# A change to a kernel

A Trainium2 kernel in raw Bass. Each change is traced through the code before it is run; then its result is given, and at the end why.

## The inputs

From the reference program:

~~~python
D_MODEL = 1024
BATCH = 1
SEQ = 256
DEPTH = 2
N_A = DEPTH // 2
N_B = DEPTH - N_A
LRU_WIDTH = D_MODEL
LRU_HEADS = 8
LRU_BLOCK = LRU_WIDTH // LRU_HEADS
LRU_CONV = 4
LRU_C = 8.0
N_HEADS = 8
HEAD_DIM = D_MODEL // N_HEADS
Q_BLOCK = 128
D_FF = 3 * D_MODEL
FFN_CONV = 3
DN_ALPHA = (2 * DEPTH) ** 0.25
DN_BETA = (8 * DEPTH) ** -0.25
LN_EPS = 1e-5
GRID_W = 64
CTX_LEN = 256
A_GROUPS = 4
A_GROUP_DIM = 128
A_WIDTH = A_GROUPS * A_GROUP_DIM
B_WIDTH = 512
CONV_WIDTH = 31
CONV_PAD = (CONV_WIDTH - 1) // 2
AB_IN = A_WIDTH + 2 * B_WIDTH
AB_MIX = A_WIDTH + B_WIDTH
C_HEADS = 4
C_KV_HEADS = 2
C_GROUP = C_HEADS // C_KV_HEADS
C_HEAD_DIM = 128
C_WIDTH = C_HEADS * C_HEAD_DIM
C_KV_WIDTH = C_KV_HEADS * C_HEAD_DIM
D_HEADS = 4
D_NOPE = 128
D_ROPE = 64
D_V = 128
Q_LORA = 384
KV_LORA = 256
D_WIDTH = D_HEADS * D_V
CD_IN = C_WIDTH + 2 * C_KV_WIDTH + Q_LORA + KV_LORA + D_ROPE
CD_MIX = C_WIDTH + D_WIDTH
ROPE_THETA = 10000.0
N_GROUPS = 4
EXPERTS_PER_GROUP = 8
TOP_K = 2
def setup_inputs(seed=0):
    out = dict(first_inputs(seed))
    for name, value in second_inputs(seed + 1).items():
        if name != "x":
            out[name + "_2"] = value
    return out
def setup_inputs(seed=0):
    import zlib
    import numpy as np
    out = dict(_drawn_inputs(seed))
    spreads = {}
    factors = {'lru_b_in': 3.617,
     'lru_conv_b': 4.266,
     'lru_b_gates': 8.0,
     'lru_b_out': 6.014,
     'ffn_conv_b': 6.565,
     'ctx_2': 3.014,
     'norm_mix_g_2': 3.889,
     'conv_b_2': 7.22,
     'conv_norm_g_2': 5.1,
     'q_norm_g_2': 8.0,
     'k_norm_g_2': 8.0,
     'cq_norm_g_2': 8.0,
     'ckv_norm_g_2': 8.0,
     'router_grp_b_2': 8.0,
     'router_exp_b_2': 5.64}
    for name, (base, spread) in spreads.items():
        noise = np.random.default_rng([zlib.crc32(name.encode()), seed]).standard_normal(out[name].shape)
        drawn = base * np.exp(spread * noise) if base else spread * noise
        out[name] = __import__('jax').numpy.asarray(drawn.astype(out[name].dtype))
    for name, factor in factors.items():
        out[name] = (out[name] * factor).astype(out[name].dtype)
    return out
~~~

## The kernel

This version passes the check below. Parts that the changes do not touch are left out, as marked.

~~~python
from contextlib import ExitStack
import numpy as np
import concourse.bass as bass
from concourse import mybir
ALU = mybir.AluOpType
ACT = mybir.ActivationFunctionType
AX = mybir.AxisListType
F32 = mybir.dt.float32
BF16 = mybir.dt.bfloat16
I32 = mybir.dt.int32
ds = bass.ds
P = 128
D = 1024
KT = D // P
S = 256
N2 = 2 * S
NH = 8
FF = 3 * D
# ... lines 19 to 26 stand in the diff
RMS_EPS = 1e-6
NE = 32
B = 64
NTOK = [2 * S, S]
NBLK = [2 * (((2 * n + NE * B) // B + 1) // 2) for n in NTOK]
CAUSAL = S + P
# ... lines 33 to 39 left out
STATIC, HEAVY, LIGHT = 4, 96, 32
LN_MEAN, LN_STD, LN_VAR = (0, 0, 0, 4), (2, 2, 2, 6), (3, 3, 3, 5)
VEC = {}
# ... lines 43 to 49 left out
]:
    VEC[_name] = _at
    _at += _cols
NVEC = _at
TAB = {}
_at = 0
# ... lines 56 to 62 stand in the diff
    _at += _cols
NTAB = _at
def places():
    order, base, room = [], [], []
    for turn in range(NE // 2):
        mixed = turn in MIXED
# ... lines 69 to 74 left out
def tables():
    t = np.zeros((P, NTAB), np.float32)
    p = np.arange(P)
    put = lambda name, a: t.__setitem__((slice(0, a.shape[0]), slice(TAB[name], TAB[name] + a.shape[1])), a)
# ... lines 79 to 87 left out
    both = lambda a: a.reshape(2, P, S).transpose(1, 0, 2).reshape(P, 2 * S)
# ... lines 89 to 91 left out
    for name, dim in (("c", 128), ("d", 64)):
# ... lines 93 to 97 left out
        put("cos_" + name, np.tile(cos, (P // dim, 1)))
        put("sin_" + name, np.tile(sin, (P // dim, 1)))
    k = np.arange(S).reshape(2, P).T
    mask = (k[:, :, None] < l[None, None, :]).astype(np.float64)
    put("mask", np.concatenate([mask[:, 0, :], mask[:, 1, P:]], 1))
    h = p % 64
# ... lines 104 to 110 stand in the diff
    key = e + (e < STATIC) * (e * 2.0 ** 15 - 2.0 ** 18)
    put("key", np.concatenate([np.tile(key, (NE, 1)), key[:, None]], 1))
    order, base, room = places()
    put("order", np.concatenate([np.tile(order, (NE, 1)), order[:, None]], 1).astype(np.float64))
    put("room", np.stack([base, room], 1).astype(np.float64))
    half = P * np.arange(4 * PAIRS)[None, :] + (2 * (p % B) + p // B)[:, None]
# ... lines 117 to 120 left out
class Chain:
    def __init__(self, eng, sem):
        self.eng, self.sem, self.n, self.turn, self.per, self.start = eng, sem, 0, None, 0, 0
    def mark(self, ins):
        self.n += 1
        ins.then_inc(self.sem, 1)
        return self.n
    def wait(self, n):
        if self.turn is None:
            self.eng.wait_ge(self.sem, n)
        else:
            self.eng.wait_ge(self.sem, self.turn * self.per + n)
    def __call__(self, ins):
        self.wait(self.mark(ins))
    def loop(self, turn, per):
        self.turn, self.per, self.start = turn, per, self.n
    def end_loop(self, turns=None):
        assert self.n - self.start == self.per, (self.n - self.start, self.per)
        self.turn = None
        if turns is not None:
            self.n = self.start + self.per * turns
def build(nc, a):
    ctx = ExitStack()
    with ctx:
        def sb(name, shape, dt=F32):
            return ctx.enter_context(nc.sbuf_tensor(name, shape, dt))
        def sem(name):
            return ctx.enter_context(nc.semaphore(name))
# ... lines 149 to 151 left out
        X = sb("X", [P, KT, N2])
        H, S3 = (ring[:, MSLOTS + j, :].rearrange("p (k n) -> p k n", k=KT) for j in range(2))
        S1 = sb("S1", [P, KT, N2])
        S2 = sb("S2", [P, KT, N2])
        vec = sb("vec", [P, NVEC])
        tab = sb("tab", [P, NTAB])
        std = sb("std", [P, 2, N2])
        modv = sb("modv", [P, 2, 48, 2])
# ... lines 160 to 170 left out
        T = ctx.enter_context(nc.psum_tensor("T", [P, 8, 512], F32))
        def tabv(name, n, off=0, rows=P):
            return tab[0:rows, TAB[name] + off:TAB[name] + off + n]
        def vc(name, i=0, n=1):
            return vec[:, VEC[name] + i:VEC[name] + i + n]
        ident, ones = tabv("ident", P), tabv("ones", P)
        def flat(t):
            return t[:, :, :].rearrange("p a n -> p (a n)")
        def part(t, off, *dims):
            n = int(np.prod(dims))
            v = flat(t)[:, off:off + n]
            if len(dims) == 2:
                return v.rearrange("p (a b) -> p a b", a=dims[0])
            if len(dims) == 3:
                return v.rearrange("p (a b c) -> p a b c", a=dims[0], b=dims[1])
            return v
# ... lines 187 to 191 left out
        chunks, c0 = [], {}
        slot_of, nth, prev, _users = [], [], [], {}
        def add(name, sources, slots):
            c0[name] = len(chunks)
            for src, s_ in zip(sources, slots, strict=True):
                c = len(chunks)
                chunks.append(src)
                slot_of.append(s_)
                users = _users.setdefault(s_, [])
                prev.append(users[-1] if users else None)
# ... lines 202 to 208 stand in the diff
        add("ffn0", [None] * 5 * NJ, ffn_slots(0, 2))
        add("kqv", [cols(a["kv_w"], 0, CH), cols(a["attn_w_q"], 0, CH), cols(a["kv_w"], CH, CH),
                    cols(a["attn_w_q"], CH, CH), cols(a["kv_w"], 2 * CH, CH), cols(a["kv_w"], 3 * CH, CH)],
            (0, 1, 2, 3, 4, 5))
        add("attn_out", [cols(a["attn_w_out"], CH * i, CH) for i in range(2)], (0, 1))
# ... lines 214 to 225 left out
        w_landed = sems("w_landed", SLOTS)
# ... lines 227 to 237 left out
        def bank(u, n=2 * S):
# ... lines 239 to 277 left out
        s_const, s_tab, s_late, s_zero = sem("s_const"), sem("s_tab"), sem("s_late"), sem("s_zero")
        s_x, s_first = sems("s_x", 4), sems("s_first", 4)
        s_cs = sem("s_cs")
        s_sp = sem("s_sp")
        xbr_ready, a_ready = sem("xbr_ready"), sem("a_ready")
        m2_ready, mult_ready, hy_ready = sem("m2_ready"), sem("mult_ready"), sem("hy_ready")
        ln_src, ln_mean, ln_xc, ln_sq, ln_var = sem("ln_src"), sem("ln_mean"), sem("ln_xc"), sem("ln_sq"), sem("ln_var")
        ln_std, ln_nrm, x_ready = sem("ln_std"), sem("ln_nrm"), sem("x_ready")
# ... lines 286 to 292 stand in the diff
        u_zero, x_gate = sem("u_zero"), sem("x_gate")
        n_sq, n_ms, n_std, n_nrm, h_ready = sem("n_sq"), sem("n_ms"), sem("n_std"), sem("n_nrm"), sem("h_ready")
        ln_rs, ln_bc, n_rs, n_bc = sem("ln_rs"), sem("ln_bc"), sem("n_rs"), sem("n_bc")
        yc_ready, yn_ready, yb_ready = sem("yc_ready"), sem("yn_ready"), sem("yb_ready")
        act_own, dve_own = sem("act_own"), sem("dve_own")
        s_out = sem("s_out")
        r = {k: sem(k) for k in (
# ... lines 300 to 303 left out
        cd_sq, cd_qk, cd_n, cd_rot = sem("cd_sq"), sem("cd_qk"), sem("cd_n"), sem("cd_rot")
        so_m, so_n = sem("so_m"), sem("so_n")
        spare_landed = sem("spare_landed")
        sc_done = (32 * PAIRS, 16 * (N_MIX + 1), 16 * (N_WIDE + 1))
        LATE, LATE_N = max(NBLK) + 2, max(NBLK) // 2 - 2 * PAIRS
        early_read, early_came = sem("early_read"), sems("early_came", 5)
# ... lines 310 to 317 left out
        def turn_of_layer(i, t0, l):
            return i if l == 0 else nc.s_assert_within(i - t0, 0, NBLK[l] // 2 - 1, skip_runtime_bounds_check_because=
                                                       "the loop runs from t0 over at most that many turns")
        ybr, xp, xbr, gi, gr, av = (part(S1, 0, 8, S), part(S1, 2048, 8, S), part(S2, 0, 8, S),
                                    part(S2, 2048, 8, S), part(S3, 0, 8, S), part(S3, 2048, 8, S))
        m2, uu, hs = part(H, 0, 8, S), part(H, 2048, 8, S), part(S1, 2048, 8, S)
# ... lines 324 to 330 stand in the diff
                                                (part(S1, 0, 2, 512), 2)) for h in range(n)]
        Hx, Hc = part(H, 0, 8, S), part(H, 2048, 8, S)
        rs_ctx = std[:, 0, S:N2]
        U = part(S2, 0, 4, 2, S + 2 * PADC)
        fa = part(H, 0, 4, 4, 256)
# ... lines 336 to 351 left out
        def spare(c):
            if c == 0:
                return X[:, :, S:N2]
            return tab[:, TAB["dft_d"]:TAB["dft_d"] + 2 * D].rearrange("p (k n) -> p k n", n=S)
        part_home = (tabv("cos_l", D).rearrange("p (f n) -> p f n", f=1), part(S2, 2048, 2, D))
        TT = [NTOK[l] // P for l in range(2)]
        nsq0 = [0, 4, 6, 10, 14, 18]
# ... lines 359 to 375 stand in the diff
            def static(c):
                if prev[c] is not None:
                    released(prev[c])
                src = chunks[c]
                k, n = src.shape[1], src.shape[2]
                sp_.dma_start(slot(c, k, n), src).then_inc(w_landed[slot_of[c]], 16)
            def ffn(l):
                base = c0[f"ffn{l}"]
                up, down, mw = a["ffn_w_up"][l], a["ffn_w_down"][l], a["mod_w"][l]
# ... lines 385 to 410 stand in the diff
                    src = weights[2][l][ds(e, 1)].rearrange("e (c p a) n -> p (e c) a n", c=2, p=P)
                    c = f0 // 2
                    sp_.dma_start(out, src[:, c, f0 - 2 * c:f1 - 2 * c, :]).then_inc(sem_, 16)
                def load(m, w, at=None, sem_=None):
                    if m % 3 == 2:
                        src, dst_ = w.rearrange("e (c p a) n -> p (e c) (a n)", c=2, p=P), mslot(m, 2, 2 * D)
                    else:
                        src, dst_ = w.rearrange("e (p k) n -> p (e k n)", p=P), ring[:, m if at is None else at, :]
                    sp_.dma_start(dst_, src).then_inc(r["landed"][m] if sem_ is None else sem_, 16)
                even, odd = r["a_even"][2 * l:2 * l + 2], r["a_odd"][2 * l:2 * l + 2]
                for m in (3, 4, 5, 2, 0, 1):
                    if l == 0 and m == 0:
                        u = u0["dft2"] + 3
                        sp_.wait_ge(full[u % 4], u // 4 + 1)
                        load_parts(0, 1, 2, part_home[0], part_landed[0])
                    if l == 1 and m == 0:
                        sp_.wait_ge(cd_rot, 2)
# ... lines 428 to 432 left out
                    load(m, weights[m % 3][l][m // 3:m // 3 + 1], sem_=even[m] if m < 2 else None)
                t0 = first_turn(sp_, l)
                if l == 1:
                    u = so_u["a", 15]
                    sp_.wait_ge(full[u % 4], u // 4 + 1)
                    load_parts(0, 2, 3, part_home[1], part_landed[1])
                for j, u in ((1, (u0["out_ab"] + 7, so_u["c", 15])[l]), (0, u0[f"rows{l}"] + 2 * TT[l] - 1)):
                    sp_.wait_ge(full[u % 4], u // 4 + 1)
# ... lines 441 to 444 left out
                def gate_up(i, e):
                    sp_.wait_ge(r["m_full"], 2 * i + 2)
# ... lines 447 to 467 left out
                def turn(i, at, sems_, first_down=0, parts=(False, False), refill=True, ahead=None, nth_part=None):
                    if refill:
                        gate_up_at(expert_of(i + 1, 0), at, sems_)
                    a0, b0 = expert_of(i, 0), expert_of(i, 1)
                    if nth_part is not None:
                        refill_in_parts(nth_part, b0, 3, r["landed"][3:5], 2 * i + 2)
                    else:
                        gate_up(i, b0)
                    if parts[0]:
                        down_rest(i, 0, a0)
                    elif first_down is not None:
                        down(i, 0, a0 if first_down == 0 else expert_of(i + 1, 0))
                    if ahead is not None:
                        refill_in_parts(ahead, expert_of(i + 2, 0), *((MSLOTS, odd) if ahead == 2 else (0, even)), 2 * i + 3)
                    if parts[1]:
                        down_rest(i, 1, b0)
                    else:
                        down(i, 1, b0)
                def late_turn(i):
                    a0, b0 = expert_of(i, 0), expert_of(i, 1)
# ... lines 488 to 541 left out
        def _(pe):
            def landed(c):
                pe.wait_ge(w_landed[slot_of[c]], 16 * nth[c])
            def dense(c, n_tiles, rhs, u, width, k_tiles=KT, n=CH, m0=0, ready=None, each=None):
                w = slot(c, k_tiles, n)
                per = 512 // width
# ... lines 548 to 594 left out
            def layer_norm(i):
# ... lines 596 to 602 left out
                if i % 2 == 0:
                    for b in range(4):
                        ins = pe.matmul(T[:, 4 + b, :], zb[:, 0:P], zb[:, :], start=True, stop=False,
                                        skip_group_check=True)
                    if i == 0:
                        ins.then_inc(g_used, 2)
# ... lines 609 to 615 left out
            def ffn(l):
                base = c0[f"ffn{l}"]
                with pe.Fori(0, NJ // 2) as i:
                    for p in range(2):
                        ca, cb, cd = (base + 5 * p + j for j in (0, 1, 4))
                        wa, wb, wd = slot(ca), slot(cb), slot(cd, MJ, D)
                        def up(m):
                            pe.wait_ge(f_conv, i * 8 + (4 * p + 24 * l + m + 1))
                            for h, w in ((0, wa), (1, wb)):
                                for k in range(KT):
                                    if p == 0 and m == 0 and h == 0:
# ... lines 627 to 633 stand in the diff
                                ins = pe.matmul(T[:, 4 + d // 2, (d % 2) * S:(d % 2 + 1) * S], wd[:, m, d * P:(d + 1) * P],
                                                gT[:, m % 2, :], start=False, stop=False, skip_group_check=True)
                            ins.then_inc(g_used, 1)
                        pe.wait_ge(w_landed[slot_of[ca]], i * 16 + 16 * nth[ca])
                        pe.wait_ge(w_landed[slot_of[cb]], i * 16 + 16 * nth[cb])
                        up(0)
                        up(1)
                        pe.wait_ge(w_landed[slot_of[cd]], i * 32 + 16 * nth[cd])
                        down(0)
                        up(2)
# ... lines 644 to 663 stand in the diff
                        pe.wait_ge(n_sq, nsq0[r] + k // 2 + 1)
                    ins = quarter_sums(sq[:, off + k, 0:n], n, k == 0, k == k_tiles - 1)
                ins.then_inc(n_ms, 1)
# ... lines 667 to 674 left out
            def route(l):
# ... lines 676 to 702 left out
                pe.matmul(bank(u)[:, 0:tt * NE], tabv("before", P), rt[:, 0:tt * NE], start=True, stop=False,
                          skip_group_check=True)
# ... lines 705 to 821 left out
                def turn(i, at, sems_, nth_, at1, sems1, nth1, elsewhere=False, homes=(0, 0), late=False, first=False,
                         down_early=False, came=(None, None), next_in_parts=False):
                    turn_hidden(i, 0)
                    if first:
                        up(i, 1, at1, sems1, nth1, in_parts=True)
                    turn_tokens(i + 1)
                    if not first:
                        up(i, 1, at1, sems1, nth1, in_parts=not late, came=came[0])
                    down(i, 0, elsewhere, homes[0])
                    turn_hidden(i, 1)
                    if down_early:
                        down(i, 1, home=homes[1])
                    if not late:
                        up(i + 1, 0, at, sems_, nth_, in_parts=next_in_parts, came=came[1])
                    if not down_early:
                        down(i, 1, home=homes[1])
                    if late:
                        up(i + 1, 0, at, sems_, nth_)
# ... lines 840 to 955 left out
            for what, h in att_order:
# ... lines 957 to 983 left out
                elif what == "b":
# ... lines 985 to 987 left out
                    ins = pe.matmul(bank(u)[:, S:CAUSAL], tabv("suffix", P), ll[:, S:CAUSAL], start=True, stop=True,
                                    skip_group_check=True)
                else:
                    ww = zw_at[h]
                    pe.matmul(bank(u, S), vv[:, 0, h * P:(h + 1) * P], ww[:, 0:S], start=True, stop=False,
                              skip_group_check=True)
# ... lines 994 to 1002 left out
            ffn(1)
            c, ua = c0["in_ab"], u0["in_ab"]
            GATE, VALUE, FOURIER = 0, 1, 2
# ... lines 1006 to 1013 stand in the diff
                    ins = pe.matmul(pair(ua + unit)[:, i, :], slot(c + j)[:, k, m * P:(m + 1) * P], src[:, k, :],
                                    start=(k == 0), stop=(k == KT - 1))
                if i == 1:
                    ins.then_inc(full[(ua + unit) % 4], 1)
# ... lines 1018 to 1224 left out
        def _(act):
# ... lines 1226 to 1232 left out
            def ln_root(i):
                act.wait_ge(ln_var, i + 1)
                A(std[:, 0, 0:S // 4], T[:, LN_VAR[i], 0:S // 4], ACT.Sqrt, scale=1.0 / D, bias=LN_EPS).then_inc(ln_std, 1)
            def ln_bias(i):
                for k in range(KT):
                    act.wait_ge(ln_nrm, 8 * i + k + 1)
                    A(x1[:, k, :], lns[:, k, :], ACT_F, bias=vc("ln_b", 8 * i + k)).then_inc(x_ready, 1)
# ... lines 1240 to 1243 left out
            def ffn(l):
                nc.scalar.preload_act_table(ACT.Gelu_apprx_tanh)
                with act.Fori(0, NJ // 2) as i:
                    for t, m in ((t, t % 4) for t in range(8)):
                        for h in range(2):
                            cw = 3 * 48 * l + 2 * 48 + 24 * h + t
# ... lines 1250 to 1264 stand in the diff
                        wait(2 * j + 1)
                    A(sq[:, off + 2 * j:off + 2 * j + 2, 0:n], src[:, 2 * j:2 * j + 2, 0:n],
                      ACT.Square).then_inc(n_sq, 1)
            def norm_root(r, k_tiles=KT, n=N2):
                act.wait_ge(n_ms, r + 1)
                A(std[:, 0, 0:n // 4], T[:, 7, 0:n // 4], ACT.Sqrt, scale=1.0 / (k_tiles * P), bias=RMS_EPS).then_inc(n_std, 1)
            def norm_shift(shift, n=N2, out=H):
                l, w, q = shift
                for k in range(KT):
                    act.wait_ge(n_nrm, 8 * q + k + 1)
                    for v in range(n // S):
                        ins = A(out[:, k, v * S:(v + 1) * S], out[:, k, v * S:(v + 1) * S], ACT_F,
                                bias=modv[:, l, 24 * w + k, v:v + 1])
                    ins.then_inc(h_ready, 1)
            def norm(r, src, k_tiles=KT, n=N2, sq=S1, off=0, wait=None, shift=None, table=None):
                nc.scalar.preload_act_table(ACT.Sqrt)
                norm_squares(r, src, k_tiles, n, sq, off, wait)
# ... lines 1282 to 1366 left out
                def turn(q):
                    gate(t0 + q, 1)
                    hand_over(q, 0)
                    gate_next(q, False)
                    hand_over(q, 1)
# ... lines 1372 to 1570 left out
            norm(4, X, n=S, wait=lambda k: read(act, u0["out_cd"] + k // 2), shift=(1, 1, 3), table=ACT.Exp)
            route(1)
            experts(1)
            norm(5, X, n=S, sq=S2, wait=lambda k: read(act, u0["comb1"] + k // 2))
        @block.vector
        def _(dve):
            own = Chain(dve, dve_own)
            V = nc.vector
            STT = V.scalar_tensor_tensor
# ... lines 1580 to 1599 left out
            def ffn(l):
                base = c0[f"ffn{l}"]
                if l == 0:
                    dve.sem_inc(f_conv, 2)
                    dve.sem_inc(g_ready, 2)
# ... lines 1605 to 1616 stand in the diff
                        else:
# ... lines 1618 to 1675 stand in the diff
                        in1=T[:, 4 + k // 2, (k % 2) * S:(k % 2 + 1) * S], op0=ALU.mult, op1=ALU.add)\
                        .then_inc(ln_src, 1)
            def norm_rs(r, n=N2):
# ... lines 1679 to 1697 left out
            def rows(l, turn, n):
                step = 4 // TT[l]
                for t in range(TT[l]):
                    oh = onehot[:, t, :]
                    V.tensor_scalar(oh, tabv("iota", P), rel[:, t:t + 1], None, ALU.is_equal)\
                        .then_inc(r["oh_own"], step)
                    dve.wait_ge(r["oh_own"], (0 if turn is None else turn * 5) + (n + step * (t + 1)))
# ... lines 1705 to 1713 left out
            def route(l):
# ... lines 1715 to 1726 left out
                iota = lambda w: tab[:, TAB["iota"]:TAB["iota"] + w].unsqueeze(1).to_broadcast([P, tt, w])
# ... lines 1728 to 1764 left out
                n1 = own.mark(V.tensor_scalar(kcol, bank(u + 1)[0:NE, NE:NE + 1], float(NE), tabv("key", 1, NE, NE),
                                              ALU.mult, ALU.add))
# ... lines 1767 to 1840 left out
                own.mark(V.tensor_scalar(to[:, 0:m], held[:, 0:m], tabv("row_at", 1), float(2 ** 20), ALU.is_le, ALU.mult))
# ... lines 1842 to 1876 left out
                    own(V.tensor_scalar(late, tab[:, TAB["iota"]:TAB["iota"] + nx], 2.0, rt[:, 816 + NE - 1:816 + NE],
                                        ALU.mult, ALU.is_lt))
# ... lines 1879 to 1948 left out
                    own(V.tensor_scalar(onehot[:, t, :], tabv("iota", P), rel[:, t:t + 1], rt[:, 740 + t:741 + t],
                                        ALU.is_equal, ALU.mult))
                    own(V.tensor_scalar(other, tabv("iota", P), rel[:, 4 + t:5 + t], rt[:, 744 + t:745 + t],
                                        ALU.is_equal, ALU.mult))
# ... lines 1953 to 1956 left out
            def combine(l):
# ... lines 1958 to 1965 left out
                for v in range(tt // 2):
                    for j in range(4):
                        u = u0[f"comb{l}"] + 4 * v + j
                        got(dve, u)
                        for i in range(2):
                            k = 2 * j + i
                            ins = STT(out=X[:, k, v * S:(v + 1) * S], in0=pair(u)[:, i, :],
                                      scalar=modv[:, l, 40 + k, v:v + 1], in1=X[:, k, v * S:(v + 1) * S],
# ... lines 1974 to 1979 stand in the diff
            dve.wait_ge(s_sp, 2)
            e, t_, t2, q_ = sp[:, 1, :], sp[:, 2, :], sp[:, 3, :], sp[:, 4, :]
# ... lines 1982 to 1996 left out
            for k in range(8):
                read(dve, u0["lru_x"] + k // 2)
                cw = lambda t: vc("lru_conv_w", 8 * t + k)
# ... lines 2000 to 2028 left out
            ffn(0)
            layer_norm(1)
            def scales(l):
                for q in range(2 * l, 2 * l + 2):
                    w = q % 2
# ... lines 2034 to 2040 stand in the diff
            for k in range(KT):
                STT(out=Hc[:, k, :], in0=X[:, k, S:N2], scalar=gsv[:, 0, k, 1:2], in1=rs_ctx, op0=ALU.mult,
                    op1=ALU.mult).then_inc(c_nrm, 1)
            dve.wait_ge(s_tab, 16)
            mask = tabv("mask", CAUSAL)
            for what, h in att_order:
# ... lines 2047 to 2059 left out
                elif what == "b":
# ... lines 2061 to 2066 left out
                    V.tensor_tensor(zw_at[h], zw_at[h], mask, ALU.mult).then_inc(at_w, 1)
# ... lines 2068 to 2071 left out
            ua = u0["in_ab"]
            last = {}
# ... lines 2074 to 2085 left out
            def taps(m, t, v0, v1):
                y = S3[:, m, :].rearrange("p (a n) -> p a n", a=2)[:, v0:v1, :]
                w = vc("conv_w", 4 * t + m)
                if t == 0:
                    ins = V.tensor_scalar(y, U[:, m, v0:v1, 0:S], w, vc("conv_b", m), ALU.mult, ALU.add)
                else:
                    own.wait(last[m, v0])
                    ins = STT(out=y, in0=U[:, m, v0:v1, t:t + S], scalar=w, in1=y, op0=ALU.mult, op1=ALU.add)
                if t == CONV - 1 and v0 == 0:
                    ins.then_inc(yc_ready, 1)
                else:
                    last[m, v0] = own.mark(ins)
            ctx_taps = [(m, t, 1, 2) for t in range(CONV) for m in range(2)]
            gated_ctx(0)
            for tap in ctx_taps[0:10]:
                taps(*tap)
            norm_rs(0, n=S)
# ... lines 2103 to 2109 stand in the diff
                taps(*tap)
            for m in range(2):
                gated_x(m)
# ... lines 2113 to 2288 left out
    vec = _np.concatenate([tiles(v) for v in (
        g["lru_b_in"], g["lru_conv_w"], g["lru_conv_b"],
        g["lru_b_gates"].reshape(8, 2, 128).transpose(1, 0, 2), g["lru_a_param"], g["lru_b_out"],
        g["ffn_conv_w"], g["ffn_conv_b"], g["ln_g"], g["ln_b"], g["c_2"], g["c_ctx_2"], g["mod_b_2"],
        g["norm_mix_g_2"], g["norm_ffn_g_2"], g["conv_w_2"], g["conv_b_2"], g["conv_norm_g_2"],
        g["q_norm_g_2"], g["k_norm_g_2"], g["cq_norm_g_2"], g["ckv_norm_g_2"], g["final_norm_g_2"])], 1)
# ... lines 2295 to 2313 left out
~~~

## The check

Each version is built for the chip and then run in the instruction-level simulator with its race detector on. The run must end, and the outputs must be finite and agree with the reference within bounds. A version can fail by a data race, a semaphore race, a deadlock, NaN or inf, wrong values, a read of memory that it has not written, or a refusal by the build. The simulator fills memory that was never written with NaN and refuses most reads of bytes that still belong to an earlier tile.

## Change 1, to the kernel above

~~~diff
--- before.py
+++ after.py
@@ -19,8 +19,9 @@
 CH = 512
 NJ = FF // CH
 MJ = CH // P
-SLOTS = 6
+SLOTS = 8
 MSLOTS = 6
+MOD_SLOT = 7
 PAIRS = 7
 ALPHA = (2 * 2) ** 0.25
 LN_EPS = 1e-5
@@ -56,7 +57,7 @@
 for _name, _cols in [
     ("ident", 128), ("suffix", 128), ("before", 128), ("ones", 128), ("swap", 128), ("dft_d", 256),
     ("cos_l", 512), ("sin_l", 512), ("cos_c", 256), ("sin_c", 256), ("cos_d", 256), ("sin_d", 256),
-    ("mask", CAUSAL), ("iota", 128), ("thresh", 8), ("row_at", 3), ("fold", 128), ("fold_swap", 128), ("pick", 33),
+    ("mask", CAUSAL), ("iota", 128), ("thresh", 8), ("row_at", 3), ("fold", 128), ("fold_swap", 128), ("fold_strip", 32),
     ("key", NE + 1), ("order", NE + 1), ("room", 2), ("home", 4 * PAIRS + 2 * N_MIX),
 ]:
     TAB[_name] = _at
@@ -104,7 +105,7 @@
     put("fold", (h[:, None] == h[None, :]).astype(np.float64))
     put("fold_swap", (h[:, None] == (h[None, :] ^ 1)).astype(np.float64))
     put("iota", np.tile(p, (P, 1)).astype(np.float64))
-    put("pick", np.tile(np.arange(33) == 1, (P, 1)).astype(np.float64))
+    put("fold_strip", (p[:, None] % 32 == np.arange(32)[None, :]).astype(np.float64))
     put("thresh", np.tile(np.arange(8) * B, (P, 1)).astype(np.float64))
     put("row_at", np.stack([p % B, B + p % LIGHT, p % LIGHT], 1).astype(np.float64))
     e = np.arange(NE)
@@ -202,7 +203,7 @@
                 users.append(c)
                 nth.append(len(users))
         def ffn_slots(a0, a1):
-            return [x for j in range(NJ) for x in ((a0, a1)[j % 2], (a0, a1)[j % 2] + 1, 4, 4, 5)]
+            return [x for j in range(NJ) for x in ((a0, a1)[j % 2], (a0, a1)[j % 2] + 1, 4, MOD_SLOT, 5)]
         add("lru_in", [cols(a["lru_w_in"], CH * i, CH) for i in (2, 3, 0, 1)], (0, 1, 2, 3))
         add("gates", [a["lru_w_gates"].rearrange("n p g -> p n g")], (4,))
         add("lru_out", [cols(a["lru_w_out"], CH * i, CH) for i in range(2)], (5, 3))
@@ -286,7 +287,7 @@
         f_full, f_id, f_conv, f_gelu = sem("f_full"), sem("f_id"), sem("f_conv"), sem("f_gelu")
         g_ready, g_used = sem("g_ready"), sem("g_used")
         mod_acc_ready, mod_sum, mod_out = sem("mod_acc_ready"), sem("mod_sum"), sem("mod_out")
-        mod_row, mod_turned = sem("mod_row"), sem("mod_turned")
+        f_gate, mod_red = sem("f_gate"), sem("mod_red")
         at_ln, at_l, at_e, at_w0, at_w = sem("at_ln"), sem("at_l"), sem("at_e"), sem("at_w0"), sem("at_w")
         gs_ready = sem("gs_ready")
         c_sq, c_ms, c_std, c_nrm, c_ready = sem("c_sq"), sem("c_ms"), sem("c_std"), sem("c_nrm"), sem("c_ready")
@@ -324,7 +325,8 @@
         hy, lo = part(S3, 0, 8, S), part(S2, 2048, 8, S)
         lns, lxc, lsq = part(H, 0, 8, S), part(S3, 2048, 8, S), part(S3, 0, 8, S)
         hab, gT = part(S1, 0, 2, 2, S), part(S1, 1024, 2, S)
-        macc, mrow = part(S1, 1536, 2, 2, CH), part(S1, 3584, CH)
+        macc, mred = part(S1, 1536, 2, 2, CH), part(S1, 3584, 2, 64)
+        mturn = part(H, 0, 2 * CH)
         kT, vv, qT, oT = part(S1, 0, 8, S), part(S1, 2048, 2, D), part(S2, 0, 8, S), part(S2, 2048, 8, S)
         zs, ze, zl = (part(S3, 1024 * j, 2, 512)[:, :, 0:CAUSAL] for j in range(3))
         zw_at = [v[:, h, 0:CAUSAL] for v, n in ((part(H, 0, 4, 512), 4), (part(S3, 3072, 2, 512), 2),
@@ -359,17 +361,16 @@
         ACT_F = ACT.Identity
         @block.sync
         def _(sp_):
-            def released(c, i=0):
+            def released(c):
                 for l in range(2):
-                    j = c - c0[f"ffn{l}"]
-                    if 0 <= j < 5 * NJ:
-                        t = j // 5
-                        if j % 5 < 2:
-                            sp_.wait_ge(f_full, i * 8 + (24 * l + 4 * t + 4))
-                        elif j % 5 < 4:
-                            sp_.wait_ge(mod_acc_ready, i * 4 + (2 * NJ * l + 2 * t + j % 5 - 1))
+                    t, j = divmod(c - c0[f"ffn{l}"], 5)
+                    if 0 <= t < NJ:
+                        if j < 2:
+                            sp_.wait_ge(f_full, 48 * l + 8 * t + 7 + j)
+                        elif j < 4:
+                            sp_.wait_ge(mod_acc_ready, 2 * NJ * l + 2 * t + j - 1)
                         else:
-                            sp_.wait_ge(g_used, i * 8 + (24 * l + 4 * t + 6))
+                            sp_.wait_ge(g_used, 24 * l + 4 * t + 6)
                         return
                 u = last_unit[c]
                 sp_.wait_ge(full[u % 4], u // 4 + 1)
@@ -385,26 +386,38 @@
                 up = up.rearrange("(k p) n -> p k n", p=P)
                 mw = mw.rearrange("(k p) n -> p k n", p=P)
                 down = down.rearrange("(f p) n -> p f n", p=P)
-                def load(i, p, j, peeled=False):
+                def load(i, p, j):
                     src = (up[:, :, ds(i * (2 * CH) + p * CH, CH)], up[:, :, ds(i * (2 * CH) + (p * CH + FF), CH)],
                            mw[:, :, ds(i * (4 * CH) + 2 * p * CH, CH)], mw[:, :, ds(i * (4 * CH) + (2 * p + 1) * CH, CH)],
                            down[:, ds(i * (2 * MJ) + p * MJ, MJ), :])[j]
                     c = base + 5 * p + j
-                    if peeled:
-                        released(prev[c])
-                    else:
-                        released(prev[c + 10], i - 1)
                     sp_.dma_start(slot(c, src.shape[1], src.shape[2]), src).then_inc(w_landed[slot_of[c]], 16)
-                def pair_of_turns(i, peeled=False):
-                    load(i, 0, 0, peeled)
-                    if not peeled:
-                        load(i - 1, 1, 3)
-                    for p, j in ((0, 1), (0, 2), (0, 4), (1, 0), (0, 3), (1, 1), (1, 2), (1, 4)):
-                        load(i, p, j, peeled)
-                pair_of_turns(0, peeled=True)
-                with sp_.Fori(1, NJ // 2) as i:
-                    pair_of_turns(i)
-                load(NJ // 2 - 1, 1, 3)
+                def up_weights(i, p):
+                    for h in range(2):
+                        sp_.wait_ge(f_full, i * 16 + (48 * l + 8 * p - 16 + 7 + h))
+                        load(i, p, h)
+                def mod_weights(i, p):
+                    for j in range(2):
+                        sp_.wait_ge(mod_acc_ready, i * 4 + (2 * NJ * l + 2 * p - 2 + j + 1))
+                        load(i, p, 2 + j)
+                def down_weights(i, p):
+                    sp_.wait_ge(g_used, i * 8 + (24 * l + 4 * p - 4 + 6))
+                    load(i, p, 4)
+                for p, j in ((0, 0), (0, 1), (0, 2), (0, 4), (1, 0), (1, 1)):
+                    if prev[base + 5 * p + j] is not None:
+                        released(prev[base + 5 * p + j])
+                    load(0, p, j)
+                sp_.wait_ge(x_ready, 16 * l + 8)
+                load(0, 0, 3)
+                with sp_.Fori(0, NJ // 2 - 1) as i:
+                    mod_weights(i, 1)
+                    up_weights(i + 1, 0)
+                    down_weights(i, 1)
+                    mod_weights(i + 1, 0)
+                    up_weights(i + 1, 1)
+                    down_weights(i + 1, 0)
+                mod_weights(NJ // 2 - 1, 1)
+                down_weights(NJ // 2 - 1, 1)
             def moe(l):
                 weights = (a["exp_w_gate"], a["exp_w_up"], a["exp_w_down"])
                 def load_parts(f0, f1, e, out, sem_):
@@ -627,7 +640,7 @@
                                         pe.wait_ge(x_ready, 16 * l + k + 1)
                                     ins = pe.matmul(T[:, m % 2, h * S:(h + 1) * S], w[:, k, m * P:(m + 1) * P],
                                                     x1[:, k, :], start=(k == 0), stop=(k == KT - 1))
-                            ins.then_inc(f_full, 1)
+                                ins.then_inc(f_full, 1)
                         def down(m):
                             pe.wait_ge(g_ready, i * 8 + (4 * p + 24 * l + m + 3))
                             for d in range(KT):
@@ -644,20 +657,14 @@
                         down(1)
                         up(3)
                         down(2)
-                        pe.wait_ge(mod_acc_ready, i * 4 + (2 * p + 2 * NJ * l + 2))
-                        if p == 0:
-                            pe.wait_ge(mod_out, i + (NJ // 2 * l + 1))
+                        pe.wait_ge(mod_red, i * 2 + (NJ * l + p + 1))
+                        pe.wait_ge(mod_out, i * 2 + (NJ * l + p + 1))
+                        sums = mred[:, p, :].rearrange("p (a q) -> p q a", q=4)
                         for q in range(4):
-                            ins = pe.matmul(T[32 * q:32 * q + 32, 2, :], tabv("pick", 32, 1 - p),
-                                            macc[:, q // 2, q % 2, :], start=(p == 0), stop=(p == 1),
-                                            skip_group_check=True)
+                            ins = pe.matmul(T[32 * q:32 * q + 32, 2, 0:16], tabv("fold_strip", 32), sums[:, q, :],
+                                            start=True, stop=True)
                         ins.then_inc(mod_sum, 1)
                         down(3)
-                        if p == 1:
-                            pe.wait_ge(mod_row, i + (NJ // 2 * l + 1))
-                            for m in range(4):
-                                ins = pe.transpose(T[:, 3, m * P:(m + 1) * P], mrow[:, m * P:(m + 1) * P], ident)
-                            ins.then_inc(mod_turned, 1)
             def norm_sums(r, k_tiles=KT, n=N2, sq=S1, off=0):
                 for k in range(k_tiles):
                     if k % 2 == 0:
@@ -1006,8 +1013,8 @@
             def in_ab(unit, i, j, m, src, ready=None):
                 if i == 0:
                     take(pe, ua + unit)
-                    if (ua + unit) % 4 == 3:
-                        pe.wait_ge(mod_out, NJ + 1)
+                    if (ua + unit) % 4 == 2:
+                        pe.wait_ge(mod_out, 2 * NJ + 1)
                 for k in range(KT):
                     if ready is not None:
                         pe.wait_ge(ready, k + 1)
@@ -1250,15 +1257,12 @@
                             cb = 48 * l + 24 * h + t
                             if h == 0:
                                 act.wait_ge(g_ready, i * 8 + (24 * l + t + 1))
-                                act.wait_ge(f_full, i * 8 + (24 * l + t + 1))
+                            act.wait_ge(f_full, i * 16 + (48 * l + 2 * t + h + 1))
                             A(hab[:, m % 2, h, :], T[:, m % 2, h * S:(h + 1) * S], ACT_F,
                               scale=vec[:, ds(i * 8 + (VEC["ffn_conv_w"] + cw), 1)],
                               bias=vec[:, ds(i * 8 + (VEC["ffn_conv_b"] + cb), 1)]).then_inc(f_id, 1)
-                        act.wait_ge(f_conv, i * 8 + (24 * l + t + 3))
+                        act.wait_ge(f_gate, i * 8 + (24 * l + t + 1))
                         A(hab[:, m % 2, 0, :], hab[:, m % 2, 0, :], ACT.Gelu_apprx_tanh).then_inc(f_gelu, 1)
-                        if t == 7:
-                            act.wait_ge(mod_sum, i * 2 + (NJ * l + 2))
-                            A(mrow, T[:, 2, :], ACT.Copy).then_inc(mod_row, 1)
             def norm_squares(r, src, k_tiles=KT, n=N2, sq=S1, off=0, wait=None):
                 for j in range(k_tiles // 2):
                     if wait is not None:
@@ -1605,12 +1609,12 @@
                     dve.sem_inc(mod_out, 1)
                     dve.wait_ge(s_cs, 2)
                 last = {}
-                def mod_steps(i, p, first, n):
-                    for q in range(first, first + n):
-                        j, k, v = q // 16, (q // 2) % 8, q % 2
+                def mod_steps(i, p, nv, first, n):
+                    for q in range(first, min(first + n, 16 * nv)):
+                        j, k, v = q // (8 * nv), q // nv % 8, q % nv
                         c = base + 5 * p + 2 + j
-                        if q % 16 == 0:
-                            dve.wait_ge(w_landed[slot_of[c]], i * 64 + 16 * nth[c])
+                        if k == 0 and v == 0:
+                            dve.wait_ge(w_landed[slot_of[c]], i * 32 + 16 * nth[c])
                         w, sc = slot(c)[:, k, :], cs[:, 8 * v + k:8 * v + k + 1]
                         if k == 0:
                             ins = V.tensor_scalar(macc[:, j, v, :], w, sc, None, ALU.mult)
@@ -1618,58 +1622,107 @@
                             own.wait(last[j, v])
                             ins = STT(out=macc[:, j, v, :], in0=w, scalar=sc, in1=macc[:, j, v, :],
                                       op0=ALU.mult, op1=ALU.add)
-                        if q % 16 == 15:
+                        if k == KT - 1 and v == nv - 1:
                             ins.then_inc(mod_acc_ready, 1)
                         else:
                             last[j, v] = own.mark(ins)
-                def conv_groups(i, p):
-                    for m in range(4):
+                def mod_strips(i, p, nv, j):
+                    if nv > 1:
+                        own.wait(last[j, 0])
+                    dve.wait_ge(mod_acc_ready, i * 4 + (2 * NJ * l + 2 * p + j + 1))
+                    n = nv * CH
+                    turned = own.mark(V.transpose(mturn[:, 0:n], flat_of(macc[:, j, 0:nv, :])))
+                    own.wait(turned)
+                    ins = V.tensor_reduce(mred[:, p, 32 * j:32 * j + 16 * nv], mturn[:, 0:n].rearrange("p (b r) -> p b r", r=32),
+                                          AX.X, ALU.add)
+                    if j == 1:
+                        ins.then_inc(mod_red, 1)
+                def flat_of(v):
+                    return v.rearrange("p v n -> p (v n)")
+                def mod_results(i, p, nv):
+                    dve.wait_ge(mod_sum, i * 2 + (NJ * l + p + 1))
+                    sums = T[:, 2, 0:16].rearrange("p (j v m) -> p j m v", j=2, v=2)[:, :, :, 0:nv]
+                    out = modv[:, l, ds(i * 16 + 8 * p, 8), 0:nv].rearrange("p (j m) v -> p j m v", j=2)
+                    bias = vec[:, ds(i * 16 + (8 * p + VEC["mod_b"] + 48 * l), 8)].rearrange("p (j m) -> p j m", j=2)
+                    V.tensor_tensor(out, sums, bias.unsqueeze(3).to_broadcast([P, 2, 4, nv]), ALU.add).then_inc(mod_out, 1)
+                def turn(i, p, nv, following):
+                    def tap(m, h, w, shift):
+                        cw = 3 * 48 * l + w * 48 + 24 * h + 4 * p + m
+                        return STT(out=hab[:, m % 2, h, shift:S], in0=T[:, m % 2, h * S:(h + 1) * S - shift],
+                                   scalar=vec[:, ds(i * 8 + (VEC["ffn_conv_w"] + cw), 1)],
+                                   in1=hab[:, m % 2, h, shift:S], op0=ALU.mult, op1=ALU.add)
+                    def taps(m, h, first, n):
                         t = 4 * p + m
-                        b = m % 2
-                        def tap(h, w, shift):
-                            cw = 3 * 48 * l + w * 48 + 24 * h + t
-                            return STT(out=hab[:, b, h, shift:S], in0=T[:, b, h * S:(h + 1) * S - shift],
-                                       scalar=vec[:, ds(i * 8 + (VEC["ffn_conv_w"] + cw), 1)],
-                                       in1=hab[:, b, h, shift:S], op0=ALU.mult, op1=ALU.add)
-                        dve.wait_ge(f_id, i * 16 + (48 * l + 2 * t + 2))
-                        n1 = own.mark(tap(0, 1, 1))
-                        n2 = own.mark(tap(1, 1, 1))
+                        dve.wait_ge(f_id, i * 16 + (48 * l + 2 * t + h + 1))
+                        n1 = own.mark(tap(m, h, 1, 1))
+                        mod_steps(i, p, nv, first, n)
                         own.wait(n1)
-                        own.mark(tap(0, 0, 2))
-                        own.wait(n2)
-                        tap(1, 0, 2).then_inc(f_conv, 1)
-                        mod_steps(i, p, (10, 16, 22, 32)[m], (4, 0, 4, 0)[m])
+                        tap(m, h, 0, 2).then_inc((f_gate, f_conv)[h], 1)
+                    def product(m):
+                        t = 4 * p + m
                         dve.wait_ge(f_gelu, i * 8 + (24 * l + t + 1))
+                        dve.wait_ge(f_conv, i * 8 + (24 * l + t + 3))
                         dve.wait_ge(g_used, i * 8 + (24 * l + t + 1))
-                        V.tensor_tensor(gT[:, b, :], hab[:, b, 0, :], hab[:, b, 1, :], ALU.mult).then_inc(g_ready, 1)
-                        mod_steps(i, p, (14, 16, 26, 32)[m], (2, 6, 6, 0)[m])
-                def mod_results(i):
-                    dve.wait_ge(mod_turned, i + (NJ // 2 * l + 1))
-                    sums = T[:, 3, :].rearrange("p (m j v n) -> p j m v n", m=4, j=2, v=2)
-                    for p in range(2):
-                        bias = vec[:, ds(i * 16 + (8 * p + VEC["mod_b"] + 48 * l), 8)]
-                        for j in range(2):
-                            ins = V.tensor_tensor(modv[:, l, ds(i * 16 + (8 * p + 4 * j), 4), :], sums[:, j, :, :, p],
-                                                  bias[:, 4 * j:4 * j + 4].unsqueeze(2).to_broadcast([P, 4, 2]),
-                                                  ALU.add)
-                    ins.then_inc(mod_out, 1)
-                def pair_of_turns(i, more):
-                    conv_groups(i, 0)
-                    dve.wait_ge(mod_sum, i * 2 + (NJ * l + 1))
-                    mod_steps(i, 1, 0, 10)
-                    conv_groups(i, 1)
-                    if more:
-                        dve.wait_ge(mod_sum, i * 2 + (NJ * l + 2))
-                        mod_steps(i + 1, 0, 0, 10)
-                    mod_results(i)
-                per, turns = 2 * (4 * 3 + 30), NJ // 2 - 1
-                mod_steps(0, 0, 0, 10)
-                with dve.Fori(0, turns) as i:
-                    own.loop(i, per)
-                    pair_of_turns(i, True)
-                own.end_loop(turns)
-                last = {key: n + per * (turns - 1) for key, n in last.items()}
-                pair_of_turns(turns, False)
+                        V.tensor_tensor(gT[:, m % 2, :], hab[:, m % 2, 0, :], hab[:, m % 2, 1, :], ALU.mult).then_inc(g_ready, 1)
+                    if nv == 2:
+                        taps(0, 0, 11, 1)
+                        mod_steps(i, p, nv, 12, 2)
+                        taps(0, 1, 14, 1)
+                        mod_steps(i, p, nv, 15, 1)
+                        product(0)
+                        taps(1, 0, 16, 1)
+                        mod_strips(i, p, nv, 0)
+                        mod_steps(i, p, nv, 17, 1)
+                        taps(1, 1, 18, 1)
+                        product(1)
+                        mod_steps(i, p, nv, 19, 5)
+                        taps(2, 0, 24, 1)
+                        mod_steps(i, p, nv, 25, 2)
+                        taps(2, 1, 27, 1)
+                        product(2)
+                        mod_steps(i, p, nv, 28, 4)
+                        mod_strips(i, p, nv, 1)
+                    else:
+                        taps(0, 0, 5, 1)
+                        taps(0, 1, 6, 1)
+                        mod_steps(i, p, nv, 7, 1)
+                        product(0)
+                        taps(1, 0, 8, 1)
+                        mod_strips(i, p, nv, 0)
+                        taps(1, 1, 9, 1)
+                        product(1)
+                        mod_steps(i, p, nv, 10, 2)
+                        taps(2, 0, 12, 1)
+                        mod_steps(i, p, nv, 13, 1)
+                        taps(2, 1, 14, 1)
+                        product(2)
+                        mod_steps(i, p, nv, 15, 1)
+                        mod_strips(i, p, nv, 1)
+                    taps(3, 0, 0, 0)
+                    taps(3, 1, 0, 0)
+                    product(3)
+                    if following is not None:
+                        mod_steps(*following, 0, 3)
+                    mod_results(i, p, nv)
+                    if following is not None:
+                        mod_steps(*following, 3, (2, 8)[following[2] - 1])
+                def streams(i):
+                    return 2 if l == 0 or i == 0 else 1
+                def pair_of_turns(i, nv, following):
+                    turn(i, 0, nv, (i, 1, nv))
+                    turn(i, 1, nv, following)
+                per, turns = 2 * (4 * 2 + 30 + 2), NJ // 2 - 1
+                mod_steps(0, 0, 2, 0, 11)
+                if l == 0:
+                    with dve.Fori(0, turns) as i:
+                        own.loop(i, per)
+                        pair_of_turns(i, 2, (i + 1, 0, 2))
+                    own.end_loop(turns)
+                    last = {key: n + per * (turns - 1) for key, n in last.items()}
+                else:
+                    for i in range(turns):
+                        pair_of_turns(i, streams(i), (i + 1, 0, streams(i + 1)))
+                pair_of_turns(turns, streams(turns), None)
                 dve.wait_ge(g_used, 24 * (l + 1) + 2)
                 for k in range(KT):
                     STT(out=lns[:, k, :], in0=x1[:, k, :], scalar=ALPHA,
@@ -1974,6 +2027,7 @@
                                       op0=ALU.mult, op1=ALU.add)
                         ins.then_inc(free[u % 4], 1)
             V.memset(zb[:, :], 0.0).then_inc(s_zero, 1)
+            V.memset(modv[:, 1, :, :].rearrange("p c v -> p (c v)"), 0.0)
             dve.wait_ge(s_const, 16 * N_CONST)
             STT(out=sp[:, 0, :], in0=vc("lru_a", 0, 8), scalar=-1.0, in1=vc("lru_a", 0, 8), op0=ALU.mult, op1=ALU.max)\
                 .then_inc(s_sp, 1)
@@ -2034,7 +2088,7 @@
                     gain = vc(("norm_mix_g", "norm_ffn_g")[w], 8 * l, 8).unsqueeze(2).to_broadcast([P, 8, 2])
                     own(V.tensor_scalar(gsv[:, q, :, :], modv[:, l, 24 * w + 8:24 * w + 16, :], 1.0, None, ALU.add))
                     own(V.tensor_tensor(gsv[:, q, :, :], gsv[:, q, :, :], gain, ALU.mult))
-            dve.wait_ge(mod_out, NJ // 2 + 1)
+            dve.wait_ge(mod_out, NJ + 1)
             scales(0)
             dve.wait_ge(c_std, 1)
             own(V.reciprocal(rs_ctx, rs_ctx))
@@ -2103,7 +2157,7 @@
             for tap in ctx_taps[10:18]:
                 taps(*tap)
             norm_scale(0, lambda k, v: gsv[:, 0, k, v:v + 1], n=S, out=Hx)
-            dve.wait_ge(mod_out, NJ + 1)
+            dve.wait_ge(mod_out, 2 * NJ + 1)
             scales(1)
             dve.sem_inc(gs_ready, 1)
             for tap in ctx_taps[18:]:
~~~

### Trace

1. The diff, hunk by hunk.
- SLOTS goes 6→8, with MOD_SLOT 7. Table `pick` (33 columns) becomes `fold_strip` (32).
- `ffn_slots` puts the second mod chunk in slot 7, which is `S3` (`ring[:, MSLOTS + j]`, j=1).
- Semaphores `f_gate` and `mod_red` replace `mod_row` and `mod_turned`.
- `mred` (S1 3584, 128 columns) replaces `mrow`. `mturn` is H 0:1024.
- SP: `released` and the load order are rewritten.
- PE: `f_full` is raised per half, and four fold matmuls go to bank 2, columns 0:16.
- `in_ab` waits `mod_out` 2*NJ+1 for bank 2.
- ACT: a wait per half, then `f_gate` before Gelu.
- DVE: steps, strips, results, taps and products are rewritten. `modv[:, 1]` gets a memset. The `mod_out` waits are doubled.

2. Slot 7 over `S3`. Can the first load overwrite `lxc` or `lsq`? SP waits `x_ready, 16 * l + 8`, which is 8 and 24. Those are the last biased tiles of the layer norms before each ffn. `ln_bias` waits `ln_nrm`, so `lxc` is consumed by then. Later loads wait `mod_acc_ready`. Closed.

3. `mturn` over `lns`. The first transpose follows `taps(0, *)`, which waits on `f_id`, hence `f_full`, hence PE's waits for all eight `x_ready`. ACT's reads of `lns` are over. `Hc` starts at H 2048, clear of 0:1024. At the end `lns` is rewritten after `g_used` 24(l+1)+2; PE reached that only after `mod_red`. Closed.

4. SP counts, l=0.
- Trip i=0: `mod_weights(0,1)` waits `mod_acc_ready` 1 and 2 (turn 0). `up_weights(1,0)` waits `f_full` 7 and 8 (turn 0, m=3, each half). `down_weights(0,1)` waits `g_used` 6, which is the initial 2 plus four. `mod_weights(1,0)` waits 3 and 4, `up_weights(1,1)` 15 and 16, `down_weights(1,0)` 10.
- Trip i=1 adds 4, 16 and 8 to these.
- The tail loads turn 5 after `mod_acc_ready` 9 and 10 and `g_used` 22.
- Slots 4 and 7 now serve two chunks per pair, which matches `i * 32 + 16 * nth[c]`.
- For l=1, `released` on the last slot-4 chunk asks for 11, which is turn 5, j=0.

No load waits on an event that needs that load. Closed.

5. DVE step counts.
- nv=2: 11 steps are done ahead, and the turn names 11; 12–13; 14; 15; 16; 17; 18; 19–23; 24; 25–26; 27; 28–31. `following` does 3+8=11.
- nv=1: 5 ahead, then 5 through 15.
- Marks per turn: 8 taps, 30 steps, 2 transposes, so 40; `per` is 80, as computed. The 11 ahead-steps are the body's last marks, so the `last` numbers shift by exactly `per`.

`mod_strips(…,0)` follows step 15 and waits both last accumulations. Closed.

6. Fold arithmetic. Column 128m+32q+c is block b=4m+q. The Trainium skill's VectorE page says the transpose works on independent 32×32 blocks, so the reduction leaves strip sums at partition 32s+c. `fold_strip` adds the four strips into partition 32q+c, column 8j+4v+m. `mod_results` reads `(j v m)` into modv tile 16i+8p+4j+m. That is right. With nv=1 the v=1 entries of `mred` are finite leftovers of i=0 and are not read out. `modv[:, 1, 16:, 1]` is zeroed for `scales(1)`; layer 1's context needs only tiles 0–15, written at i=0. Closed.

7. Bank 2 handshakes. PE at turn t waits `mod_red` t+1 and `mod_out` t+1; with the initial 1, the latter is turn t−1's result. DVE raises `mod_red` before `taps(3, …)`. `mod_results` waits `mod_sum` t+1, which PE raises before `down(3)`. `scales(0)` needs 7 and gets 1+6. `scales(1)` and `in_ab` need 13. No cycle.

8. Banks 0 and 1. PE runs `for h, w in ((0, wa), (1, wb))` into `T[:, m % 2, h * S:(h + 1) * S]`. One row of T's 512 fp32 is 2 KiB, so both halves are one bank on all partitions. The removed line raised `f_full` once, after both halves. It is now inside the h loop.
- Turn 0, m=0: `f_full` becomes 1 after half 0. ACT waits `i * 16 + (48 * l + 2 * t + h + 1)` = 1 and reads `T[:, 0, 0:256]`.
- PE goes on at once with eight matmuls into `T[:, 0, 256:512]`. At m=0 nothing between the halves makes it wait for ACT.

Is there a wait that keeps PE off the bank? `f_conv` is tested only on entry to `up(m)`, before half 0. `x_ready` is tested only for p=0, m=0, h=0, and the weight waits come before `up(0)`. Nothing orders ACT's read against half 1.

9. The same on the reading side. `taps(0, 0, …)` waits `f_id` 1, ACT's first half only. DVE then reads `T[:, 0, 0:255]` while ACT may read `T[:, 0, 256:512]` after `f_full` 2. The removed code waited `f_id` 2t+2 before either tap. Different bytes do not separate them: the Trainium skill's PSUM page says any two different engines on one bank and quadrant collide even at disjoint columns, reads against reads included.

10. Does later timing spread them? In a middle trip (m=2, turn 2) `f_conv` again guards only entry. ACT may lag because of `g_ready`, but no semaphore makes it lag. At t=0 `g_ready` already holds 2, so ACT is free to start. Eight fp32 matmuls of 256 columns are still to be issued when `f_full` is 1, so the overlap is likely.

11. Hab and product. Gelu waits `f_gate` t+1 after the second half-0 tap. The product waits `f_gelu` t+1, `f_conv` t+3 and `g_used` t+1. `hab` reuse waits `g_ready` t+1. Closed.

12. Weighing. The counts, slots and fold close. What stays open is the shared bank: PE writing one half while ACT or DVE reads the other, and ACT against DVE, with no ordering wait. Its first chance is the first ffn turn. The one doubt is whether disjoint halves of a bank are reported; if not, the outputs should agree. The forecast is a PSUM bank conflict.

Verdict before the run: it fails with a data race (chance of passing: 42 in 100).

### Result

The version failed with a data race.

~~~text
PsumBankConflict: PSUM bank conflict (core 0): Activation READ(T) and the earlier PE WRITE(T) both use PSUM bank 0, partitions 0-31, and nothing orders them: the earlier instruction is PE instruction #282 and engine Activation is only synchronized with PE instructions through #274.
Prior Instruction I-2074 :  PE Matmult out=[dt.float32@T_set+256:[[4096, 128], [1, 256]]] in=[dt.float32@X_set+3584:[[4096, 128], [1, 256]], dt.float32@ring_set+7680:[[32768, 128], [1, 128]]] start_tensor_calc=False stop_tensor_calc=True tile_size=(128, 128) tile_position=(0, 0)  update:S[f_full]++1
Current Instruction I-8261 : ACT Activation out=[dt.float32@S1_set:[[4096, 128], [1, 256]]] in=[dt.float32@T_set:[[4096, 128], [1, 256]], dt.float32@vec_set:R[Activation_tmp_8253][[827, 128], [1, 1]], dt.float32@vec_set:R[Activation_tmp_8259][[827, 128], [1, 1]], 0] func=ActivationFunctionType.Identity  update:S[f_id]++1
~~~

## Trying a fix

Steps 8 and 9 found it: `PE instruction #282` is half 1's last matmul, columns 256:512 of bank 0, while ACT, synchronized only through #274, reads half 0. Both ACT reads must await both halves, and DVE's taps both `f_id` counts; SP's per-half releases stay.

~~~diff
--- before.py
+++ after.py
@@ -1258,5 +1258,5 @@
                             if h == 0:
                                 act.wait_ge(g_ready, i * 8 + (24 * l + t + 1))
-                            act.wait_ge(f_full, i * 16 + (48 * l + 2 * t + h + 1))
+                                act.wait_ge(f_full, i * 16 + (48 * l + 2 * t + 2))
                             A(hab[:, m % 2, h, :], T[:, m % 2, h * S:(h + 1) * S], ACT_F,
                               scale=vec[:, ds(i * 8 + (VEC["ffn_conv_w"] + cw), 1)],
@@ -1654,5 +1654,5 @@
                     def taps(m, h, first, n):
                         t = 4 * p + m
-                        dve.wait_ge(f_id, i * 16 + (48 * l + 2 * t + h + 1))
+                        dve.wait_ge(f_id, i * 16 + (48 * l + 2 * t + 2))
                         n1 = own.mark(tap(m, h, 1, 1))
                         mod_steps(i, p, nv, first, n)
~~~

Count 2t+2 puts PE's second half before ACT's first read, and both ACT reads before DVE's taps; `f_conv` still guards reuse. Neither producer needs the delayed reader's result for that same tile, so no cycle arises, and no increment changes. Gelu still starts from `f_gate`. The remaining risk is a hidden fault in the new strips, the bank 2 results or slot 7, whose order rests partly on left-out lines. A pass is more likely. Chance of passing: 77 in 100.

The patched version passed the check.

The run confirms the two waits as a set: `f_full` 2t+2 and `f_id` 2t+2; neither was run alone, and the patched version was not run on a chip. It cures the fault with no excess order while halves share a bank. It gives up the per-half hand-over to ACT and DVE, and keeps SP's. An alternative is one bank of `T` per half, which takes four banks with the two buffers; `down` fills banks 4 to 7, so bank 2 would be shared with the strip sums and those accesses would need an order too.

## Why change 1 failed

The deciding rule is the message's, and the Trainium skill's PSUM page agrees: two engines on one bank and quadrant at once collide, disjoint columns included. On a chip an overlap raises `PSUM_COLLISION` and mostly gives the reader wrong data, so a chip run is exposed too (not run). Before the change, one increment followed both halves, and DVE waited `f_id` 2t+2.

The trace in hindsight. The forecast was right. Step 8 decided it: `f_full` 1 releases ACT while nothing holds PE's half 1.

Step 4 is false in "For l=1, `released` on the last slot-4 chunk asks for 11": `2 * NJ * l + 2 * t + j - 1` with t=5, j=2 gives 11 for l=0 and 23 for l=1.

Step 10's "the overlap is likely" is a guess about timing; the message needs only missing order. Its "ACT may lag because of `g_ready`" does not hold at m=2: PE's `down(0)` waits for the same `g_ready` count before `up(2)`, so that wait is already met.

The doubt in step 12, whether disjoint halves of a bank are reported, is settled: they are. Step 9's second pair, ACT reading half 1 against DVE reading half 0, is not named by the message; in the patched version the `f_id` wait orders it.

To carry over. When a semaphore increment moves from the end of a pair of PSUM writes to each write, check whether both touch one bank and one 32-partition quadrant: unless another wait orders them, a reader on another engine that the first releases can then meet the second, even at disjoint columns.
